# A change to a kernel

A Trainium2 kernel in Tile. Each change is traced through the code before it is run; then its result is given, and at the end why.

## The inputs

From the reference program:

~~~python
D_MODEL = 1024
BATCH = 1
SEQ = 256
DEPTH = 2
N_MIXERS = 2
N_A_LAYERS = (DEPTH + 1) // 2
N_B_LAYERS = DEPTH // 2
HGRN_EXPAND = 128
HGRN_HEADS = D_MODEL // HGRN_EXPAND
HGRN_FDIM = HGRN_HEADS * HGRN_EXPAND
HGRN_IDIM = D_MODEL // HGRN_HEADS
HGRN_CHUNK = 64
ATTN_HEADS = 8
ATTN_HEAD_DIM = D_MODEL // ATTN_HEADS
MOBA_BLOCK = 256
MOBA_TOPK = 3
MOBA_QCHUNK = 32
REL_BUCKETS = 32
REL_MAX_DISTANCE = 1024
D_FF = -(-(8 * D_MODEL) // (3 * 256)) * 256
RMS_EPS = 1e-6
kernel_name = "hgrn2_moba_interleaved_hybrid"
_drawn_inputs = setup_inputs
def setup_inputs(seed: int = 0) -> dict:
    key = jax.random.key(seed)
    ks = jax.random.split(key, 14)
    nrm = lambda k, shape, fan_in: jax.random.normal(k, shape, jnp.float32) * (fan_in ** -0.5)
    gain = lambda k, shape: 1.0 + 0.02 * jax.random.normal(k, shape, jnp.float32)
    return {
        "x": jax.random.normal(ks[0], (BATCH, SEQ, D_MODEL), jnp.float32),
        "norm_mix": gain(ks[1], (DEPTH, D_MODEL)),
        "norm_ffn": gain(ks[2], (DEPTH, D_MODEL)),
        "hgrn_w_in": nrm(ks[3], (N_A_LAYERS, D_MODEL, 2 * HGRN_FDIM + 2 * D_MODEL), D_MODEL),
        "hgrn_lb_logits": 1.0 + 0.1 * jax.random.normal(ks[4], (N_A_LAYERS + 1, HGRN_FDIM), jnp.float32),
        "hgrn_out_norm": gain(ks[5], (N_A_LAYERS, D_MODEL)),
        "hgrn_w_out": nrm(ks[6], (N_A_LAYERS, D_MODEL, D_MODEL), D_MODEL),
        "moba_w_in": nrm(ks[7], (N_B_LAYERS, D_MODEL, 3 * D_MODEL), D_MODEL),
        "moba_w_out": nrm(ks[8], (N_B_LAYERS, D_MODEL, D_MODEL), D_MODEL),
        "rel_bias_table": 0.5 * jax.random.normal(ks[9], (REL_BUCKETS, ATTN_HEADS), jnp.float32),
        "ffn_w13": nrm(ks[10], (DEPTH, D_MODEL, 2 * D_FF), D_MODEL),
        "ffn_w2": nrm(ks[11], (DEPTH, D_FF, D_MODEL), D_FF),
        "final_norm": gain(ks[12], (D_MODEL,)),
    }
def setup_inputs(seed=0):
    import zlib
    import numpy as np
    out = dict(_drawn_inputs(seed))
    spreads = {}
    factors = {'norm_mix': 3.82,
     'norm_ffn': 2.915,
     'hgrn_lb_logits': 6.041,
     'hgrn_out_norm': 4.554,
     'final_norm': 2.883}
    for name, (base, spread) in spreads.items():
        noise = np.random.default_rng([zlib.crc32(name.encode()), seed]).standard_normal(out[name].shape)
        drawn = base * np.exp(spread * noise) if base else spread * noise
        out[name] = __import__('jax').numpy.asarray(drawn.astype(out[name].dtype))
    for name, factor in factors.items():
        out[name] = (out[name] * factor).astype(out[name].dtype)
    return out
~~~

## The kernel

This version passes the check below. Parts that the changes do not touch are left out, as marked.

~~~python
from contextlib import ExitStack
import concourse.bass as bass
import concourse.tile as tile
from concourse import mybir
from concourse._compat import with_exitstack
from concourse.masks import make_identity
FT = mybir.dt.float32
FR = mybir.dt.float32r
I32 = mybir.dt.int32
U8 = mybir.dt.uint8
AF = mybir.ActivationFunctionType
OP = mybir.AluOpType
P = 128
S = 256
D = 1024
DFF = 2816
NH = 8
KT = D // P
FTN = DFF // P
EPS = 1e-6
SCALE = float(P) ** -0.5
MASKED = -1.0e30
MAGIC = 0x5F3759DF
CHUNK = 1024
SUB = 1024
FIRST = (512, 512, 512, 512)
LEVELS = (1, 2, 4, 8, 16)
BUCKET_STARTS = tuple(range(17)) + (21, 27, 35, 46, 59, 77, 99, 128, 166, 216)
def weight_plan():
    plan = []
    def token_major(name, c0):
        for k in range(KT - 2):
            for nh in range(2):
                plan.append((name, 0, k, c0 + 512 * nh, 512))
        for nh in range(2):
            for k in (KT - 2, KT - 1):
                plan.append((name, 0, k, c0 + 512 * nh, 512))
    def column(name, layer, c0, ks=range(KT)):
        for k in ks:
            plan.append((name, layer, k, c0, P))
    def rows(name, layer, k):
        for j in range(KT):
            plan.append((name, layer, k, P * j, P))
    def last_rows(name, layer, nk):
        for j in range(KT):
            column(name, layer, P * j, (nk - 2, nk - 1))
    def all_rows(name):
        for k in range(KT - 2):
            rows(name, 0, k)
        last_rows(name, 0, KT)
    def ffn(layer):
        for k in range(KT - 2):
            for j in range(4):
                plan.append(("ffn_w13", layer, k, P * j, P))
                plan.append(("ffn_w13", layer, k, DFF + P * j, P))
        for j in range(4):
            for half in range(2):
                column("ffn_w13", layer, half * DFF + P * j, (KT - 2, KT - 1))
        def w2(k):
            if layer == 0:
                rows("ffn_w2", layer, k)
            else:
                for nh in range(2):
                    plan.append(("ffn_w2", layer, k, 512 * nh, 512))
        for j in range(4, FTN):
            column("ffn_w13", layer, P * j)
            column("ffn_w13", layer, DFF + P * j)
            w2(j - 4)
        for k in range(FTN - 4, FTN - 2):
            w2(k)
        if layer == 0:
            last_rows("ffn_w2", layer, FTN)
        else:
            w2(FTN - 2)
            w2(FTN - 1)
    token_major("hgrn_w_in", 2 * D)
    for h in range(NH):
        column("hgrn_w_in", 0, D + P * h)
        column("hgrn_w_in", 0, P * h)
        column("hgrn_w_in", 0, 3 * D + P * h)
    all_rows("hgrn_w_out")
    ffn(0)
    token_major("moba_w_in", 2 * D)
    for h in range(NH):
        column("moba_w_in", 0, P * h)
        column("moba_w_in", 0, D + P * h)
    all_rows("moba_w_out")
    ffn(1)
    return plan
NCOLS = sum(p[4] for p in weight_plan())
NCHUNK = NCOLS // CHUNK
assert NCHUNK * CHUNK == NCOLS
class Buf:
    def __init__(self, ring):
        self.ring, self.tile, self.readers, self.writers, self.held = ring, None, [], [], False
    def __getitem__(self, i):
        return self.tile[i]
class Ring:
    def __init__(self, make, bufs):
        self.make, self.bufs, self.past = make, bufs, []
    def new(self, held=False):
        b = Buf(self)
        b.held = held
        return b
class Op:
    __slots__ = ("eng", "cost", "fn", "deps", "alloc", "due", "seq", "end", "nbytes", "early")
class Order:
    LAT = 130.0
    WINDOW = 450.0
    EARLY = 1500.0
    def __init__(self):
        self.clock = {"V": 0.0, "A": 0.0, "G": 0.0, "S": 0.0}
        self.now = 0.0
        self.tile = 0.0
        self.dma = 0.0
        self.wait = {"V": [], "A": [], "G": [], "S": [], "T": []}
        self.seq = 0
    def op(self, eng, cost, fn, reads=(), writes=(), alloc=(), due=0.0, nbytes=0, early=None):
        o = Op()
        o.early = self.EARLY if early is None else early
        o.eng, o.cost, o.fn, o.alloc, o.nbytes = eng, cost, fn, tuple(alloc), nbytes
        o.due, o.end, o.seq = self.tile + due, None, self.seq
        self.seq += 1
        deps = []
        for b in reads:
            deps += b.writers
        for b in writes:
            deps += b.readers
        o.deps = [d for d in dict.fromkeys(deps)]
        for b in reads:
            b.readers.append(o)
        for b in tuple(writes) + o.alloc:
            b.writers.append(o)
        self.wait[eng].append(o)
        return o
    def free_at(self, ring):
        if len(ring.past) < ring.bufs:
            return 0.0
        b = ring.past[-ring.bufs]
        if b.held:
            return None
        t = 0.0
        for u in b.readers + b.writers:
            if u.end is None:
                return None
            t = max(t, u.end)
        return t
    def ready(self, o):
        t = 0.0
        for d in o.deps:
            if d.end is None:
                return None
            t = max(t, d.end)
        for b in o.alloc:
            f = self.free_at(b.ring)
            if f is None:
                return None
            t = max(t, f)
        return t + self.LAT
# ... lines 160 to 175 left out
    def pick(self, eng, limit):
        best = None
        for o in self.wait[eng]:
            if best is not None and (o.due, o.seq) > (best[0].due, best[0].seq):
                continue
            t = self.ready(o)
            if t is not None and t <= limit - (o.early if eng == "T" else 0.0):
                best = (o, t)
        return best
# ... lines 185 to 200 left out
        for _ in range(20000):
# ... lines 202 to 212 left out
        raise RuntimeError([(o.eng, o.due, o.fn) for w in self.wait.values() for o in w][:20])
    def written(self, *bufs):
        def cond():
            t = 0.0
            for b in bufs:
                if not b.writers:
                    return None
                for w in b.writers:
                    if w.end is None:
                        return None
                    t = max(t, w.end)
            return t + self.LAT
        self.need(cond)
    def main(self, cost, tiles=0.0):
        self.now += cost
        self.tile += tiles
    def flush(self):
        while any(self.wait.values()):
            self.pump()
            self.now += 25.0
def cv(n, fast=False):
    return ((n / 2 if fast else n) + 66) / 0.96
def ca(n, ptr=0):
    return n / 1.2 + 93 + 93 * ptr
def cg(n):
    return 150 + 2.1 * n
def ct(n):
    return 4 * max(n, P) / 2.4 + 3
MM = 109.2
@with_exitstack
def hybrid_trunk(ctx: ExitStack, tc: tile.TileContext, wts, xT, par, gfin, tab, onehot, masks, out):
    nc = tc.nc
    V, A, G, T = nc.vector, nc.scalar, nc.gpsimd, nc.tensor
    ctx.enter_context(tc.manual_schedule())
    sb = ctx.enter_context(tc.tile_pool(name="sb", bufs=1))
    ps = ctx.enter_context(tc.tile_pool(name="ps", bufs=4, space=bass.MemoryType.PSUM))
    dr = ctx.enter_context(tc.tile_pool(name="dr", bufs=1, space=bass.MemoryType.DRAM))
    od = Order()
    rings = {}
    def ring(tag, shape, bufs, dt=FT):
        if tag not in rings:
            rings[tag] = Ring(lambda: sb.tile(shape, dt, name=tag, tag=tag, bufs=bufs), bufs)
        return rings[tag]
    def new(tag, shape, bufs=1, dt=FT, held=False):
        return ring(tag, shape, bufs, dt).new(held)
    def alias(tag, other, shape, dt=FT):
        o = rings[other]
        wide = [P, S + 48] if other in ("q1", "k1") else shape
        rings[tag] = Ring(lambda: sb.tile(wide, dt, name=tag, tag=other, bufs=o.bufs)[:, :shape[1]], o.bufs)
        rings[tag].past = o.past
    def lay_out():
        sb.tile([P, 96], FT, name="lead")
        for t in ("whi", "wlo"):
            ring(t, [P, SUB], NSUB, FR).make()
        sb.tile([P, 48], FT, name="gap")
# ... lines 268 to 270 left out
        for part in "qk":
            sb.tile([P, 16], FT, name=f"gap{part}1")
            rings[f"{part}1"] = Ring(lambda part=part: sb.tile([P, S + 48], FT, name=f"{part}1", tag=f"{part}1",
                                                              bufs=2)[:, :S], 2)
            rings[f"{part}1"].make()
            sb.tile([P, 16], FT, name=f"gap{part}2")
# ... lines 277 to 279 left out
    def fixed(tag, shape, dt=FT):
        b = new(tag, shape, 1, dt)
        b.tile = b.ring.make()
        return b
    for g in "AB":
        rings["ps" + g] = Ring(lambda g=g: ps.tile([P, 512], FT, name="ps" + g, tag=g, bufs=4), 4)
    def bank(g, held=False):
        return rings["ps" + g].new(held)
    def main_bank(g):
        b = bank(g, held=True)
        r = b.ring
        od.need(lambda: od.free_at(r))
        b.tile = r.make()
        r.past.append(b)
        return b
    class Mark:
        def __init__(self, end):
            self.end = end
    def wrote(b):
        b.writers = [Mark(od.now)]
    plan = weight_plan()
    RAW, NSUB = 6, 6
# ... lines 302 to 308 left out
    ws = {"piece": 0, "sub": 0, "col": 0, "made": 0}
# ... lines 310 to 326 left out
                od.op("V", cv(n, True), lambda h=h, r=r, n=n: V.tensor_copy(h[:, :n], r[:, :n]), reads=[r], alloc=[h],
                      due=due - 10)
# ... lines 329 to 331 left out
            od.op("V", cv(n), lambda h=h, lo=lo, r=r, o=o, n=n: V.tensor_tensor(
                lo[:, :n], r[:, o:o + n], h[:, :n].bitcast(FT), op=OP.subtract), reads=[r, h], alloc=[lo], due=due + .01)
            ws["made"] += 1
    class Piece:
        def __init__(self, i, c, n):
            self.i, self.c, self.n = i, c, n
        @property
        def hi(self):
            od.written(hi_b[self.i])
            return hi_b[self.i][:, self.c:self.c + self.n]
        @property
        def lo(self):
            od.written(lo_b[self.i])
            return lo_b[self.i][:, self.c:self.c + self.n]
    keep = {"from": None}
    def piece(name, layer, k, c0, n):
        assert plan[ws["piece"]] == (name, layer, k, c0, n), (plan[ws["piece"]], (name, layer, k, c0, n))
        ws["piece"] += 1
        if ws["col"] == subs[ws["sub"]][2]:
            ws["sub"] += 1
            ws["col"] = 0
            if keep["from"] is None:
                free_subs(ws["sub"])
        i, c = ws["sub"], ws["col"]
        make_subs(i + NSUB + 4)
        ws["col"] += n
        return Piece(i, c, n)
    def free_subs(upto):
        for j in range(max(0, upto - 12), upto):
            if hi_b[j].held:
                hi_b[j].held = lo_b[j].held = False
                hi_b[j].readers.append(Mark(od.now))
                lo_b[j].readers.append(Mark(od.now))
    def mm(o, a, b, start=False, stop=False):
        T.matmul(o, a, b, start=start, stop=stop, skip_group_check=True)
    class X:
        def __init__(self, tag, k, bufs=2):
            self.h = new(f"{tag}h{k}", [P, S], bufs, FR, held=True)
            self.l = new(f"{tag}l{k}", [P, S], bufs, FR, held=True)
        @property
        def hi(self):
            od.written(self.h)
            return self.h.tile
        @property
        def lo(self):
            od.written(self.l)
            return self.l.tile
        def free(self):
            for b in (self.h, self.l):
                b.held = False
                b.readers.append(Mark(od.now))
    def mm_w(o, w, x, start=False, stop=False):
        mm(o, w.hi, x.hi, start=start)
        od.main(MM)
        mm(o, w.lo, x.hi)
        od.main(MM)
        mm(o, w.hi, x.lo, stop=stop)
        od.main(MM, 1)
        od.pump()
    def mm_x(o, x, w, tt, start=False, stop=False, cost=2 * MM, tiles=2.0):
        c = slice(tt * P, tt * P + P)
        mm(o, x.hi[:, c], w.hi, start=start)
        od.main(cost, tiles / 3)
        mm(o, x.hi[:, c], w.lo)
        od.main(cost, tiles / 3)
        od.pump()
        mm(o, x.lo[:, c], w.hi, stop=stop)
        od.main(cost, tiles / 3)
        od.pump()
    warm = sb.tile([P, 1], FT, name="warm")
    V.memset(warm, 0.0)
    A.activation(warm, warm, AF.Copy)
    ones = sb.tile([P, 1], FT, name="ones")
    V.memset(ones, 1.0)
    mhalf = sb.tile([P, 2], FT, name="mhalf")
    V.memset(mhalf, -0.5)
    ident = sb.tile([P, P], FT, name="ident")
    make_identity(nc, ident)
    wb = main_bank("A")
    for _ in range(8):
        mm(wb[:, :P], ident, ident, start=True, stop=True)
    wb.held = False
    od.clock["A"] = 2900.0
    od.now = 1000.0
    pv = fixed("pv", [P, 8, KT])
    od.op("S", 60, lambda: A.dma_start(pv.tile, par), writes=[pv], nbytes=32768, due=-100)
    hT = sb.tile([P, KT, S], FT, name="hT")
# ... lines 419 to 423 left out
    NMK = 2 * P + 64 * 2 * len(LEVELS)
# ... lines 425 to 427 left out
    od.op("S", 60, lambda: nc.sync.dma_start(mk.tile, masks), writes=[mk], nbytes=NMK * P, due=65)
# ... lines 429 to 431 left out
    od.op("S", 60, lambda: nc.sync.dma_start(oh.tile, onehot), writes=[oh], nbytes=60000, due=100)
    od.op("S", 60, lambda: nc.sync.dma_start(tb[:32, :], tab), writes=[tb], nbytes=4000, due=100)
    gain = lambda i: pv[:, i, :]
    def split_x(x, k, g, due):
        hi, lo, h = x[k].h, x[k].l, hb[k]
        od.op("A", ca(S, 1), lambda: A.activation(hi.tile, hT[:, k, :], AF.Copy, scale=gain(g)[:, k:k + 1]),
              reads=[h, pv], alloc=[hi], due=due)
        od.op("V", 396, lambda: V.scalar_tensor_tensor(lo.tile, hT[:, k, :], gain(g)[:, k:k + 1], hi.tile.bitcast(FT),
                                                       op0=OP.mult, op1=OP.subtract),
              reads=[h, pv, hi], alloc=[lo], due=due + .1)
    class Stats:
        def __init__(self):
            self.acc = None
        def add(self, fn, n, bs, due):
            if self.acc is None:
                self.acc = a = new("sqacc", [P, 512], 2)
                od.op("A", ca(n), lambda: A.activation(a[:, :n], fn(), AF.Square), reads=bs, alloc=[a], due=due)
            else:
                a = self.acc
                s = new("sq", [P, 512], 2)
                od.op("A", ca(n), lambda: A.activation(s[:, :n], fn(), AF.Square), reads=bs, alloc=[s], due=due)
                od.op("V", cv(n), lambda: V.tensor_tensor(a[:, :n], a[:, :n], s[:, :n], op=OP.add),
                      reads=[s, a], writes=[a], due=due)
        def add_half(self, i, fn, bs, due):
            c = slice(i % 2 * S, i % 2 * S + S)
            if i % 2 == 0:
                self.part = new(*(("sqacc", [P, 512], 2) if self.acc is None else ("sq", [P, 512], 2)))
            s = self.part
            od.op("A", ca(S), lambda: A.activation(s[:, c], fn(), AF.Square), reads=bs if i % 2 == 0 else [*bs, s],
                  due=due, **(dict(alloc=[s]) if i % 2 == 0 else dict(writes=[s])))
            if i % 2 and self.acc is None:
                self.acc = s
            elif i % 2:
                a = self.acc
                od.op("V", cv(512), lambda: V.tensor_tensor(a.tile, a.tile, s.tile, op=OP.add), reads=[s, a], writes=[a],
                      due=due)
        def finish(self, g, due):
            a = self.acc
            b = bank(g)
            od.op("V", cv(S), lambda: V.tensor_tensor(a[:, :S], a[:, :S], a[:, S:], op=OP.add), reads=[a], writes=[a],
                  due=due)
            def sums():
                for tt in range(2):
                    mm(b[:, tt:tt + 1], a[:, tt * P:tt * P + P], ones, start=(tt == 0), stop=True)
            od.op("T", 430, sums, reads=[a], alloc=[b], due=due, early=700.0)
            v = new("nv", [P, 2], 2)
            od.op("V", 80, lambda: V.tensor_scalar(v.tile, b[:, :2], 1.0 / D, EPS, op0=OP.mult, op1=OP.add),
                  reads=[b], alloc=[v], due=due - 40)
            self.col = y = new("ny", [P, 2], 4)
            od.op("G", 500, lambda: G.tensor_tensor(y.tile, v.tile, mhalf, op=OP.pow), reads=[v], alloc=[y], due=due)
            c = bank(g)
            def spread():
                for tt in range(2):
                    T.transpose(c[:, tt * P:tt * P + P], y[:, tt:tt + 1].to_broadcast([P, P]), ident)
            od.op("T", 220, spread, reads=[y], alloc=[c], due=due, early=700.0)
            self.row = r = new("rrow", [P, S], 2)
            od.op("A", ca(S), lambda: A.activation(r.tile, c[:, :S], AF.Copy), reads=[c], alloc=[r], due=due - 40)
    def residual(i, b, x, g, stats, row, due):
        h2 = hT[:, 2 * i:2 * i + 2, :]
        flat = lambda: b[:, :].rearrange("p (j t) -> p j t", j=2)
        if row is not None:
            t = new("yt", [P, 2, S], 2)
            od.op("V", cv(512), lambda: V.tensor_tensor(t.tile, flat(), row.tile.unsqueeze(1).to_broadcast([P, 2, S]),
                                                        op=OP.mult), reads=[b, row], alloc=[t], due=due)
            od.op("V", cv(512), lambda: V.tensor_tensor(h2, t.tile, h2, op=OP.add), reads=[t], writes=hb[2 * i:2 * i + 2], due=due)
        else:
            od.op("V", cv(512), lambda: V.tensor_tensor(h2, flat(), h2, op=OP.add), reads=[b], writes=hb[2 * i:2 * i + 2], due=due)
        for k in (2 * i, 2 * i + 1):
            split_x(x, k, g, due)
        stats.add(lambda: h2.rearrange("p j t -> p (j t)"), 512, hb[2 * i:2 * i + 2], due + 8)
    def out_rows(name, layer, k, us, banks, nk, done):
        if k == nk - 2:
            return
        ks = (k - 1, k) if k == nk - 1 else (k,)
        for j in range(KT):
            b, s = banks[j // 2], (j % 2) * S
            for kk in ks:
                mm_w(b[:, s:s + S], piece(name, layer, kk, P * j, P), us[kk], start=(kk == 0 and j % 2 == 0),
                     stop=(kk == nk - 1))
            if k == nk - 1 and j % 2:
                wrote(b)
                done(j // 2)
                b.held = False
        for kk in ks:
            us[kk].free()
    def token_major(name, c0, x, g, evac):
        banks = [[main_bank(g) for _ in range(2)] for _ in range(2)]
        for k in range(KT - 2):
            for nh in range(2):
                w = piece(name, 0, k, c0 + 512 * nh, 512)
                for tt in range(2):
                    mm_x(banks[nh][tt][:, :], x[k], w, tt, start=(k == 0))
        for nh in range(2):
            keep["from"] = ws["sub"]
            w = [piece(name, 0, k, c0 + 512 * nh, 512) for k in (KT - 2, KT - 1)]
            for tt in range(2):
                b = banks[nh][tt]
                for n, k in enumerate((KT - 2, KT - 1)):
                    mm_x(b[:, :], x[k], w[n], tt, stop=(n == 1))
                wrote(b)
                evac(nh, tt, b)
                b.held = False
            keep["from"] = None
            free_subs(ws["sub"])
    def feature_major(name, layer, c0, x, g):
        b = main_bank(g)
        for k in range(KT):
            mm_w(b[:, :S], piece(name, layer, k, c0, P), x[k], start=(k == 0), stop=(k == KT - 1))
        wrote(b)
        b.held = False
        return b
    st0 = Stats()
    x0 = {k: X("x", k) for k in range(KT)}
    for k in range(KT):
        split_x(x0, k, 0, 8 * k - 5)
    for i in range(4):
        st0.add(lambda i=i: hT[:, 2 * i:2 * i + 2, :].rearrange("p j t -> p (j t)"), 512, hb[2 * i:2 * i + 2], 16 + 8 * i)
    st0.finish("A", 15)
    lbm, le, lb, oml = (fixed(n, [P, KT]) if n != "le" else fixed(n, [P, 2, KT]) for n in ("lbm", "le", "lb", "oml"))
    od.op("V", 80, lambda: V.tensor_tensor(lbm.tile, gain(5), gain(6), op=OP.max), reads=[pv], writes=[lbm], due=12)
    for i in range(2):
        od.op("V", 80, lambda i=i: V.tensor_tensor(le[:, i], gain(5 + i), lbm.tile, op=OP.subtract), reads=[lbm],
              writes=[le], due=12)
    od.op("A", 110, lambda: A.activation(le.tile, le.tile, AF.Exp), reads=[le], writes=[le], due=12)
    od.op("V", 80, lambda: V.tensor_tensor(lbm.tile, le[:, 0], le[:, 1], op=OP.add), reads=[le], writes=[lbm], due=30)
    od.op("V", 120, lambda: V.reciprocal(lbm.tile, lbm.tile), reads=[lbm], writes=[lbm], due=30)
    od.op("V", 80, lambda: V.tensor_tensor(lb.tile, le[:, 0], lbm.tile, op=OP.mult), reads=[le, lbm], writes=[lb], due=30)
    od.op("V", 80, lambda: V.tensor_scalar(oml.tile, lb.tile, -1.0, 1.0, op0=OP.mult, op1=OP.add), reads=[lb],
          writes=[oml], due=30)
    xs = {k: X("x", k) for k in range(KT)}
    def scaled_x(k):
        f = new("xsf", [P, S], 3)
        hi, lo = xs[k].h, xs[k].l
        due = 72 + 1.5 * k
        od.op("V", 396, lambda: V.scalar_tensor_tensor(f.tile, hT[:, k, :], gain(0)[:, k:k + 1], st0.row.tile,
                                                       op0=OP.mult, op1=OP.mult), reads=[st0.row, hb[k]],
              alloc=[f], due=due)
        od.op("A", ca(S), lambda: A.activation(hi.tile, f.tile, AF.Copy), reads=[f], alloc=[hi], due=due)
        od.op("V", cv(S), lambda: V.tensor_tensor(lo.tile, f.tile, hi.tile.bitcast(FT), op=OP.subtract),
              reads=[f, hi], alloc=[lo], due=due)
    for k in range(KT):
        scaled_x(k)
    ii = new("ii", [P, 2, D])
    ii.tile = ii.ring.make()
    ii.ring.past.append(ii)
    def evac_i(nh, tt, b):
        od.op("A", ca(512, 1), lambda: A.activation(ii[:, tt, 512 * nh:512 * nh + 512], b[:, :], AF.Copy,
                                                    scale=st0.col[:, tt:tt + 1]),
              reads=[b, st0.col], writes=[ii], due=4)
    token_major("hgrn_w_in", 2 * D, x0, "B", evac_i)
    pms = [fixed(f"pm{i}", [P, 3, P]) for i in range(2)]
    for t in pms:
        od.op("G", 300, lambda t=t: G.memset(t.tile, 0.0), writes=[t], due=0)
    us = {}
    sto = Stats()
    def normed(h, b, due):
        if h:
            return b, lambda: b[:, :S]
        t = new("xsf", [P, S], 3)
        od.op("V", cv(S), lambda: V.tensor_tensor(t.tile, b[:, :S], st0.row.tile, op=OP.mult), reads=[b, st0.row],
              alloc=[t], due=due)
        return t, lambda: t.tile
    class Core:
        def __init__(self, h):
            self.h = h
            self.f = new("ff", [P, S], 2)
            self.so = new("so", [P, S], 3)
            self.Q = {m: new(f"q{m}", [P, S], 2) for m in (1, 2, 4, 8, 16, 32, 64)}
            self.K = {m: new(f"k{m}", [P, S], 2) for m in (1, 2, 4, 8, 16, 32, 64)}
            self.tot = {1: self.f}
        def forget(self, b):
            h, f = self.h, self.f
            b, src = normed(h, b, 6)
            sg = new("sgf", [P, S], 2)
            od.op("A", ca(S), lambda: A.activation(sg.tile, src(), AF.Sigmoid), reads=[b], alloc=[sg], due=6)
            od.op("A", ca(S, 2), lambda: A.activation(f.tile, sg.tile, AF.Identity, scale=oml[:, h:h + 1],
                                                      bias=lb[:, h:h + 1]), reads=[sg, oml, lb], alloc=[f], due=6)
            k1 = self.K[1]
            od.op("A", ca(S), lambda: A.activation(k1.tile, f.tile, AF.Identity, scale=-1.0, bias=1.0), reads=[f],
                  alloc=[k1], due=7)
            for m in (1, 2, 4, 8, 16, 32):
                a, t = self.tot[m], new(f"tot{2 * m}", [P, S // (2 * m)], 2)
                self.tot[2 * m] = t
                def prod(a=a, t=t):
                    v = a.tile.rearrange("p (b z) -> p b z", z=2)
                    G.tensor_tensor(t.tile, v[:, :, 0], v[:, :, 1], op=OP.mult)
                od.op("G", cg(S // (2 * m)), prod, reads=[a], alloc=[t], due=8)
        def query(self, b):
            f, q1 = self.f, self.Q[1]
            b, src = normed(self.h, b, 6)
            sg = new("sgq", [P, S], 3)
            self.mov = mov = new("mov", [P, 2, 192], 2)
            two = lambda t: t.rearrange("p (a t) -> p a t", a=2)
            od.op("A", ca(S), lambda: A.activation(sg.tile, src(), AF.Sigmoid), reads=[b], alloc=[sg], due=6)
            od.op("V", cv(S), lambda: V.tensor_tensor(mov[:, :, :P], two(src()), two(sg.tile), op=OP.mult),
                  reads=[b, sg], alloc=[mov], due=6)
            od.op("V", cv(S), lambda: V.tensor_tensor(two(q1.tile), mov[:, :, :P], two(f.tile), op=OP.mult),
                  reads=[mov, f], alloc=[q1], due=7)
            od.op("A", ca(P), lambda: A.activation(
                mov[:, :, P:], q1.tile.rearrange("p (a t z) -> p a t z", a=2, z=2)[:, :, :, 1], AF.Copy),
                reads=[q1], writes=[mov], due=8)
            for n, m in enumerate((1, 2, 4, 8, 16, 32, 64)):
                self.step(m, 9 + 3 * n)
            self.scores(30)
        def gate(self, b):
            so = self.so
            b, src = normed(self.h, b, 12)
            od.op("A", ca(S), lambda: A.activation(so.tile, src(), AF.Sigmoid), reads=[b], alloc=[so], due=12)
        def step(self, m, due):
            Q, K, tot = self.Q, self.K, self.tot[m]
            nb = S // (2 * m)
            if m < 64:
                q, qn, k, kn = Q[m], Q[2 * m], K[m], K[2 * m]
                v4 = lambda t: t.tile.rearrange("p (b z m) -> p b z m", z=2, m=m)
                bc = lambda z: tot.tile.rearrange("p (b z) -> p b z", z=2)[:, :, z:z + 1].to_broadcast([P, nb, m])
                od.op("V", cv(P), lambda: V.tensor_tensor(v4(qn)[:, :, 1], v4(q)[:, :, 1], bc(0), op=OP.mult),
                      reads=[q, tot], alloc=[qn], due=due)
                od.op("V", cv(P), lambda: V.tensor_tensor(v4(kn)[:, :, 0], v4(k)[:, :, 0], bc(1), op=OP.mult),
                      reads=[k, tot], alloc=[kn], due=due)
                o = od.op("A", ca(P), lambda: A.activation(v4(qn)[:, :, 0], v4(q)[:, :, 0], AF.Copy), reads=[q],
                          writes=[qn], due=due + .1)
                o.deps.append(qn.writers[0])
                o = od.op("A", ca(P), lambda: A.activation(v4(kn)[:, :, 1], v4(k)[:, :, 1], AF.Copy), reads=[k],
                          writes=[kn], due=due + .1)
                o.deps.append(kn.writers[0])
                if m == 32:
                    v2 = lambda t: t.tile.rearrange("p (a x) -> p a x", a=2)
                    od.op("A", ca(64), lambda: A.activation(v2(k)[:, :, 96:128], v2(kn)[:, :, 0:32], AF.Copy), reads=[kn],
                          writes=[k], due=due + .2)
                    od.op("A", ca(P), lambda: A.activation(
                        q.tile.rearrange("p (a y z x) -> p a y z x", a=2, y=2, z=2)[:, :, :, 0],
                        v2(qn)[:, :, 64:128].rearrange("p a (y x) -> p a y x", y=2), AF.Copy), reads=[qn], writes=[q],
                        due=due + .2)
                return
            self.q128, self.k128 = q, k = new("q128", [P, P], 2), new("k128", [P, P], 2)
            Q, K = Q[64], K[64]
            def last():
                A.activation(q[:, 64:], Q[:, 192:], AF.Copy, scale=tot[:, 2:3])
                A.activation(q[:, :64], Q[:, P:192], AF.Copy)
                A.activation(k[:, :64], K[:, :64], AF.Copy, scale=tot[:, 1:2])
                A.activation(k[:, 64:], K[:, 64:P], AF.Copy)
            od.op("A", 4 * ca(64) + 186, last, reads=[Q, K, tot], alloc=[q, k], due=due)
        def scores(self, due):
            h, Q, K, mov = self.h, self.Q, self.K, self.mov
            pm = pms[h % 2]
            moff = {m: 2 * P + P * i for i, m in enumerate(LEVELS)}
            def take(b, c, m, stride=64):
                dst = pm.tile.rearrange("p a (b z m) -> p a b z m", z=2, m=m)
                src = b[:, c:c + 2 * stride].rearrange("p (a x) -> p a x", a=2)[:, :, stride - 64:]
                src = src.rearrange("p a (b m) -> p a b m", m=m)
                msk = mk[:, moff[m]:moff[m] + P].rearrange("p (a b m) -> p a b m", a=2, m=m)
                r = P - m
                V.copy_predicated(dst[:r, 0:3:2, :, 1], msk[:r], src[:r])
            def level(b, c, m):
                o = Q[m].tile.rearrange("p (a b z m) -> p a b z m", a=2, z=2, m=m)[:, :, :, 1]
                for a in range(2):
                    mm(b[:P - m, c + 64 * a:c + 64 * a + 64], K[m][:, a * P:a * P + P - m], o[:, a], start=True, stop=True)
            b0 = bank("A")
            def s0():
                for a in range(2):
                    mm(b0[:, 192 * a:192 * a + 192], K[1][:, a * P:a * P + P], mov[:, a], start=(a == 0), stop=True)
            od.op("T", 2 * ct(192), s0, reads=[K[1], mov], alloc=[b0], due=due)
            def s0e():
                v = b0[:, :384].rearrange("p (a x) -> p a x", a=2)
                V.copy_predicated(pm[:, 0:3:2, :], mk[:, :2 * P].rearrange("p (a x) -> p a x", a=2), v[:, :, :P])
            od.op("V", cv(S), s0e, reads=[b0, mk], writes=[pm], due=due)
            od.op("V", cv(P), lambda: take(b0, 0, 1, 192), reads=[b0, mk], writes=[pm], due=due)
            for m in (2, 8):
                b = bank("A")
                o1 = od.op("T", 2 * ct(64), lambda b=b, m=m: level(b, 0, m), reads=[K[m], Q[m]], alloc=[b], due=due)
                o2 = od.op("T", 2 * ct(64), lambda b=b, m=m: level(b, P, 2 * m), reads=[K[2 * m], Q[2 * m]], writes=[b],
                           due=due)
                o2.deps.append(o1)
                for i in range(2):
                    od.op("V", cv(P), lambda b=b, m=m, i=i: take(b, P * i, m << i), reads=[b, mk], writes=[pm], due=due)
            b3 = bank("A")
            def both():
                for a in range(2):
                    c = slice(a * P, a * P + P)
                    mm(b3[:, c], K[32][:, c], Q[32][:, c], start=True, stop=True)
            o2 = od.op("T", 2 * ct(P), both, reads=[K[32], Q[32]], alloc=[b3], due=due)
            o3 = od.op("T", ct(P), lambda: mm(b3[:, 2 * P:3 * P], self.k128.tile, self.q128.tile, start=True, stop=True),
                       reads=[self.k128, self.q128], writes=[b3], due=due)
            o3.deps.append(o2)
            def far():
                v = b3[:, :2 * P].rearrange("p (a x) -> p a x", a=2)
                w = b3[:, :2 * P].rearrange("p (a y z x) -> p a y z x", a=2, y=2, z=2)[:, :, :, 0]
                to = pm[:, 0:3:2, 64:128].rearrange("p a (y x) -> p a y x", y=2)
                A.activation(pm[0:32, 0:3:2, 32:64], v[0:32, :, 32:64], AF.Copy)
                A.activation(pm[64:96, 0:3:2, 96:128], v[64:96, :, 96:128], AF.Copy)
                A.activation(to[32:64], w[32:64], AF.Copy)
                A.activation(to[0:32], w[96:128], AF.Copy)
                A.activation(pm[:, 1, :], b3[:, 2 * P:3 * P], AF.Copy)
            od.op("A", 680, far, reads=[b3], writes=[pm], due=due)
            b4 = bank("A")
            hs = slice(h * P, h * P + P)
            def values():
                mm(b4[:, :S], ii[:, 0, hs], pm[:, 0:2, :].rearrange("p a t -> p (a t)"), start=True)
                mm(b4[:, P:S], ii[:, 1, hs], pm[:, 2, :], stop=True)
            od.op("T", ct(S) + ct(P), values, reads=[ii, pm], alloc=[b4], due=due)
            self.b4 = b4
        def result(self):
            h, so, b4 = self.h, self.so, self.b4
            due = 30
            us[h] = X("x", h)
            hi, lo = us[h].h, us[h].l
            u = new("u", [P, S], 3)
            od.op("V", 396, lambda: V.scalar_tensor_tensor(u.tile, b4[:, :S], gain(4)[:, h:h + 1], so.tile, op0=OP.mult,
                                                           op1=OP.mult), reads=[b4, so], alloc=[u], due=due)
            sto.add_half(h, lambda: b4[:, :S], [b4], due)
            od.op("A", ca(S), lambda: A.activation(hi.tile, u.tile, AF.Copy), reads=[u], alloc=[hi], due=due)
            od.op("V", cv(S), lambda: V.tensor_tensor(lo.tile, u.tile, hi.tile.bitcast(FT), op=OP.subtract),
                  reads=[u, hi], alloc=[lo], due=due)
    for h in range(NH):
        c = Core(h)
        xx = xs if h else x0
        c.forget(feature_major("hgrn_w_in", 0, D + P * h, xx, "B"))
        c.query(feature_major("hgrn_w_in", 0, P * h, xx, "B"))
        c.gate(feature_major("hgrn_w_in", 0, 3 * D + P * h, xx, "B"))
        c.result()
        if h == 0:
            for k in range(KT):
                x0[k].free()
    for k in range(KT):
        xs[k].free()
    sto.finish("A", 40)
    ring("yt", [P, 2, S], 2)
    for n, m in enumerate((1, 2, 4, 8, 16, 32, 64)):
        alias(f"hh{n}", f"q{m}", [P, S], FR)
        alias(f"hl{n}", f"k{m}", [P, S], FR)
    alias("lg", "mov", [P, 2, 192])
    alias("pt", "sq", [P, 512])
    x1 = {k: X("x", k) for k in range(KT)}
    st1 = Stats()
    banks = [main_bank("B") for _ in range(4)]
    for k in range(KT):
        out_rows("hgrn_w_out", 0, k, us, banks, KT, lambda i: residual(i, banks[i], x1, 2, st1, sto.row, 4 * i))
    st1.finish("B", 30)
    REP = 16
    scr = dr.tile([P, 384], FT, name="scr")
    scr_b = Buf(None)
    e = new("be", [P, 384])
    eb = bank("B")
    tbr = new("tbr", [33, P])
    od.op("A", ca(P), lambda: A.activation(tbr.tile.rearrange("b (h r) -> b h r", r=REP),
                                           tb.tile.unsqueeze(2).to_broadcast([33, NH, REP]), AF.Copy),
          reads=[tb], alloc=[tbr], due=80)
    od.op("T", ct(384), lambda: mm(eb[:, :384], tbr.tile, oh.tile, start=True, stop=True), reads=[tbr, oh], alloc=[eb], due=80)
    od.op("A", ca(384), lambda: A.activation(e.tile, eb[:, :384], AF.Copy), reads=[eb], alloc=[e], due=80)
    od.op("G", 1000, lambda: G.dma_start(scr, e.tile), reads=[e], writes=[scr_b], nbytes=196608, due=80)
    for a in range(P // REP):
        od.op("G", 1000, lambda a=a: G.dma_start(
            bt[REP * a:REP * a + REP, :].rearrange("p (h s) -> p h s", h=NH),
            bass.AP(tensor=scr.tensor, offset=scr.offset + 127 - REP * a, ap=[[383, REP], [REP * 384, NH], [1, S]])),
            reads=[scr_b], writes=[bt], nbytes=131072, due=90)
    def swiglu(layer, x, stats, gu, down):
        hs = {}
        def hidden(j, b):
            gs = new("sgq", [P, S], 3)
            sg = new("u", [P, S], 3)
            due = 6
            od.op("V", cv(S), lambda: V.tensor_tensor(gs.tile, b[:, :S], stats.row.tile, op=OP.mult),
                  reads=[b, stats.row], alloc=[gs], due=due)
            od.op("A", ca(S), lambda: A.activation(sg.tile, gs.tile, AF.Sigmoid), reads=[gs], alloc=[sg], due=due)
            od.op("V", cv(S), lambda: V.tensor_tensor(gs.tile, gs.tile, sg.tile, op=OP.mult), reads=[sg], writes=[gs], due=due)
            od.op("V", cv(S), lambda: V.tensor_tensor(sg.tile, b[:, S:], gs.tile, op=OP.mult), reads=[b, gs], writes=[sg],
                  due=due)
            x = X("h", j % 7)
            hi, lo = x.h, x.l
            od.op("A", ca(S), lambda: A.activation(hi.tile, sg.tile, AF.Copy), reads=[sg], alloc=[hi], due=due + 6)
            od.op("V", cv(S), lambda: V.tensor_tensor(lo.tile, sg.tile, hi.tile.bitcast(FT), op=OP.subtract),
                  reads=[sg, hi], alloc=[lo], due=due + 6)
# ... lines 804 to 848 left out
    acc = {}
    def down0(k, hs, last=False):
        if not acc:
            acc[0] = [main_bank("B") for _ in range(4)]
        for kk in range(k, FTN if last else k + 1):
            out_rows("ffn_w2", 0, kk, hs, acc[0], FTN, lambda i: residual(i, acc[0][i], x2, 1, st2, st1.row, 4 * i))
# ... lines 855 to 869 left out
                o = od.op("V", cv(P) + 60, lambda w=w, c=c: V.scalar_tensor_tensor(
                    w[:, P:], b[:, c], st2.col[:, 0:1], w[:, :P].bitcast(FT), op0=OP.mult, op1=OP.subtract),
                    reads=[b, st2.col, w], writes=[w], due=4)
# ... lines 873 to 877 left out
    def attend(h, qb, kb):
# ... lines 879 to 881 left out
        od.op("V", 396, lambda: V.scalar_tensor_tensor(q.tile, qb[:, :S], SCALE, st2.row.tile, op0=OP.mult, op1=OP.mult),
              reads=[qb, st2.row], alloc=[q], due=2)
        od.op("V", cv(S), lambda: V.tensor_tensor(k.tile, kb[:, :S], st2.row.tile, op=OP.mult), reads=[kb, st2.row],
              alloc=[k], due=4)
        od.op("A", ca(S), lambda: A.activation(kh.tile, k.tile, AF.Copy), reads=[k], alloc=[kh], due=5)
        od.op("A", ca(P), lambda: A.activation(qs[:, :P], q[:, P:], AF.Copy), reads=[q], alloc=[qs], due=5)
        od.op("V", cv(P), lambda: V.tensor_tensor(qs[:, P:], q[:, P:], qs[:, :P].bitcast(FT), op=OP.subtract),
              reads=[q, qs], writes=[qs], due=5)
        od.op("V", cv(S), lambda: V.tensor_tensor(kl.tile, k.tile, kh.tile.bitcast(FT), op=OP.subtract),
              reads=[k, kh], alloc=[kl], due=5)
# ... lines 892 to 896 left out
        b = bank("B")
        def scores():
            mm(b[:, :P], q[:, :P], k[:, :P], start=True, stop=True)
            mm(b[:, P:384], qs[:, :P], kh.tile)
            mm(b[:, P:384], qs[:, P:], kh.tile)
            mm(b[:, P:384], qs[:, :P], kl.tile, stop=True)
        od.op("T", ct(P) + 3 * MM, scores, reads=[q, k, qs, kh, kl], alloc=[b], due=8)
        def logits():
            for tt, c, hc in parts:
                V.tensor_tensor_reduce(lg(c), b[:, c], bt[:, hc], 1.0, -3.0e38, OP.add, OP.max, mx[:, tt:tt + 1])
            V.tensor_scalar(mx.tile, mx.tile, -1.0, None, op0=OP.mult)
        od.op("V", cv(P) + cv(S) + 200, logits, reads=[b, bt], alloc=[lgb, mx], due=10)
        def exps():
            for tt, c, _ in parts:
                A.activation(lg(c), lg(c), AF.Exp, bias=mx[:, tt:tt + 1], accum_out=sm[:, tt:tt + 1])
        od.op("A", 1000, exps, reads=[lgb, mx], writes=[lgb], alloc=[sm], due=12)
        def norm():
            V.reciprocal(sm.tile, sm.tile)
            for tt, c, _ in parts:
                V.tensor_scalar(lg(c), lg(c), sm[:, tt:tt + 1], None, op0=OP.mult)
        od.op("V", 500, norm, reads=[lgb, sm], writes=[lgb], due=14)
        b2 = bank("B")
        def flip():
            for i in range(3):
                T.transpose(b2[:, i * P:i * P + P], lg(slice(i * P, i * P + P)), ident)
        od.op("T", 330, flip, reads=[lgb], alloc=[b2], due=16)
        od.op("A", ca(S), lambda: A.activation(ph.tile, b2[:, :S], AF.Copy), reads=[b2], alloc=[ph], due=18)
        od.op("A", ca(P), lambda: A.activation(pt(slice(0, P)), b2[:, S:384], AF.Copy), reads=[b2], alloc=[ptb], due=18)
        od.op("V", cv(S), lambda: V.tensor_tensor(pl.tile, b2[:, :S], ph.tile.bitcast(FT), op=OP.subtract),
              reads=[b2, ph], alloc=[pl], due=18)
        b3 = bank("B")
        def values():
            w = vsplit[h]
            mm(b3[:, :S], w[:, :P], ph.tile, start=True)
            mm(b3[:, :S], w[:, P:], ph.tile)
            mm(b3[:, :S], w[:, :P], pl.tile)
            mm(b3[:, P:S], vv[:, 1, hs], pt(slice(0, P)), stop=True)
# ... lines 934 to 936 left out
        od.op("A", ca(S), lambda: A.activation(hi.tile, b3[:, :S], AF.Copy), reads=[b3], alloc=[hi], due=22)
        od.op("V", cv(S), lambda: V.tensor_tensor(lo.tile, b3[:, :S], hi.tile.bitcast(FT), op=OP.subtract),
              reads=[b3, hi], alloc=[lo], due=22)
# ... lines 940 to 953 left out
    od.op("S", 60, lambda: A.dma_start(gf.tile, gfin.to_broadcast([P, D])), writes=[bt], nbytes=524288, due=60)
    od.op("A", ca(D), lambda: A.activation(gf.tile, gf.tile, AF.Copy, scale=-(float(D) ** 0.5) / 2), reads=[bt],
          writes=[gf], due=100)
    ht = new("ii", [P, 2, D])
    def flip_h(tt, half):
        b = bank("B")
        def turn():
            for i in range(4):
                T.transpose(b[:, i * P:i * P + P], hT[:, 4 * half + i, tt * P:tt * P + P], ident)
        od.op("T", 450, turn, reads=hb, alloc=[b], due=100)
        al = dict(alloc=[ht]) if (tt, half) == (0, 0) else dict(writes=[ht])
        o = od.op("A", ca(512), lambda: A.activation(ht[:, tt, 512 * half:512 * half + 512], b[:, :], AF.Copy),
                  reads=[b], due=100 + tt + half, **al)
        if o.alloc == ():
            o.deps.append(ht.writers[0])
# ... lines 969 to 971 left out
    FIN = ((0, 0, 512), (1, 0, 512))
    class Final:
        def __init__(self, tt):
            self.tt = tt
            self.y = new("raw", [P, SUB], RAW)
            self.g = new("raw", [P, SUB], RAW)
            self.s = new("fs", [P, 3], 2)
# ... lines 979 to 984 left out
            def add():
                V.scalar_tensor_tensor(y[:, c], b[:, o:o + n], st3.col[:, tt:tt + 1], ht[:, tt, c], op0=OP.mult, op1=OP.add)
# ... lines 987 to 994 left out
        def end(self):
# ... lines 996 to 999 left out
            def total():
                V.tensor_scalar(w[:, :1], s[:, :1], s[:, 1:2], D * EPS, op0=OP.add, op1=OP.add)
            od.op("V", 80, total, reads=[s], alloc=[w], due=due)
            od.op("A", 100, lambda: A.activation(a.tile, w[:, :1], AF.Sqrt), reads=[w], alloc=[a], due=due)
            od.op("V", 110, lambda: V.reciprocal(z.tile, a.tile), reads=[a], alloc=[z], due=due)
            def better():
                V.scalar_tensor_tensor(a.tile, z.tile, w[:, :1], z.tile, op0=OP.mult, op1=OP.mult)
                V.scalar_tensor_tensor(z.tile, a.tile, -3.0, z.tile, op0=OP.add, op1=OP.mult)
            od.op("V", 330, better, reads=[w, z, a], writes=[z, a], due=due)
            for i, (nh, o, n) in enumerate(FIN):
                c = slice(512 * nh + o, 512 * nh + o + n)
                if i == 0:
                    od.op("A", ca(n, 1), lambda c=c: A.activation(y[:, c], self.g[:, c], AF.Copy, scale=z.tile),
                          reads=[z, self.g], writes=[y], due=due)
# ... lines 1014 to 1017 left out
                od.op("S", 60, lambda c2=c2, e=(A, nc.sync)[i]: e.dma_start(out[tt * P:tt * P + P, c2], y[:, c2]),
                      reads=[y], nbytes=262144, due=due)
    def down1(k, hs, last=False):
        if not acc1:
            acc1[0] = [[main_bank("A") for _ in range(2)] for _ in range(2)]
# ... lines 1023 to 1047 left out
def _constants():
# ... lines 1049 to 1057 left out
    m = [np.tile(np.eye(P, dtype=np.float32), (1, 2))]
    for lv in LEVELS:
        t = np.arange(P).reshape(-1, 2, lv)[:, 1].reshape(1, -1)
        ok = ((s // (2 * lv)) == (t // (2 * lv))) & ((s // lv) % 2 == 0)
        m.append(np.tile(ok.astype(np.float32), (1, 2)))
    return onehot, np.concatenate(m, axis=1).astype(np.uint8)
def kernel(**inputs):
# ... lines 1065 to 1080 left out
    aps = [nc.dram_tensor(n, v.shape, mybir.dt.from_np(v.dtype), kind="ExternalInput").ap() for n, v in arrays.items()]
    aps.append(nc.dram_tensor("out_0_dram", (S, D), FT, kind="ExternalOutput").ap())
# ... lines 1083 to 1087 left out
~~~

## The check

Each version is built for the chip and then run in the instruction-level simulator with its race detector on. The run must end, and the outputs must be finite and agree with the reference within bounds. A version can fail by a data race, a semaphore race, a deadlock, NaN or inf, wrong values, a read of memory that it has not written, or a refusal by the build. The simulator fills memory that was never written with NaN and refuses most reads of bytes that still belong to an earlier tile. Tile gives a tile its slot at its first write; tiles of one tag take their slots in the order in which the code first writes them, while other ready work may be reordered; a deadlock over slots is found when the kernel is built. The race detector takes semaphore waits and drains, with what follows from them, as order. Queue order serves between TensorE's matmuls and transposes, except in the row-tile case below; on another engine it does not order a compute instruction's write after an earlier compute instruction's read, whatever the distance. It also counts as data races, when nothing orders them, two engines on one PSUM bank and 32-partition quadrant, reads included; two matmuls from different row tiles of one tiling mode into one bank and quadrant; and two Pool instructions in which different Q7 cores both read or both write the same 16 partitions, the cores being counted from each operand's start partition. A wait on an engine's compute instruction covers its earlier compute instructions. Most reads of SBUF or PSUM bytes last written under another tensor's name are refused, padding included.

## Change 1, to the kernel above

~~~diff
--- before.py
+++ after.py
@@ -26,6 +26,23 @@
 FIRST = (512, 512, 512, 512)
 LEVELS = (1, 2, 4, 8, 16)
 BUCKET_STARTS = tuple(range(17)) + (21, 27, 35, 46, 59, 77, 99, 128, 166, 216)
+EARLY_HEADS = 2
+def opening():
+    wide = [(2 * D + 512 * n, 512) for n in range(2)]
+    narrow = [(o + P * h, P) for h in range(EARLY_HEADS) for o in (D, 0, 3 * D)]
+    plan, at = [], 0
+    for k in range(KT - 2):
+        todo = [list(wide), list(narrow)]
+        while todo[0] or todo[1]:
+            room = CHUNK - at
+            some = todo[1] if todo[1] and (not todo[0] or room < 512 or (room < CHUNK and room % 512)) else todo[0]
+            c, n = some.pop(0)
+            plan.append(("hgrn_w_in", 0, k, c, n))
+            at = (at + n) % CHUNK
+    for c, n in narrow + wide:
+        for k in (KT - 2, KT - 1):
+            plan.append(("hgrn_w_in", 0, k, c, n))
+    return plan
 def weight_plan():
     plan = []
     def token_major(name, c0):
@@ -73,8 +90,8 @@
         else:
             w2(FTN - 2)
             w2(FTN - 1)
-    token_major("hgrn_w_in", 2 * D)
-    for h in range(NH):
+    plan.extend(opening())
+    for h in range(EARLY_HEADS, NH):
         column("hgrn_w_in", 0, D + P * h)
         column("hgrn_w_in", 0, P * h)
         column("hgrn_w_in", 0, 3 * D + P * h)
@@ -479,13 +496,12 @@
                   reads=[b], alloc=[v], due=due - 40)
             self.col = y = new("ny", [P, 2], 4)
             od.op("G", 500, lambda: G.tensor_tensor(y.tile, v.tile, mhalf, op=OP.pow), reads=[v], alloc=[y], due=due)
-            c = bank(g)
             def spread():
                 for tt in range(2):
-                    T.transpose(c[:, tt * P:tt * P + P], y[:, tt:tt + 1].to_broadcast([P, P]), ident)
-            od.op("T", 220, spread, reads=[y], alloc=[c], due=due, early=700.0)
+                    T.transpose(b[:, S + tt * P:S + tt * P + P], y[:, tt:tt + 1].to_broadcast([P, P]), ident)
+            od.op("T", 220, spread, reads=[y], writes=[b], due=due, early=700.0)
             self.row = r = new("rrow", [P, S], 2)
-            od.op("A", ca(S), lambda: A.activation(r.tile, c[:, :S], AF.Copy), reads=[c], alloc=[r], due=due - 40)
+            od.op("A", ca(S), lambda: A.activation(r.tile, b[:, S:], AF.Copy), reads=[b], alloc=[r], due=due - 40)
     def residual(i, b, x, g, stats, row, due):
         h2 = hT[:, 2 * i:2 * i + 2, :]
         flat = lambda: b[:, :].rearrange("p (j t) -> p j t", j=2)
@@ -562,7 +578,7 @@
     def scaled_x(k):
         f = new("xsf", [P, S], 3)
         hi, lo = xs[k].h, xs[k].l
-        due = 72 + 1.5 * k
+        due = 84 + 1.5 * k - od.tile
         od.op("V", 396, lambda: V.scalar_tensor_tensor(f.tile, hT[:, k, :], gain(0)[:, k:k + 1], st0.row.tile,
                                                        op0=OP.mult, op1=OP.mult), reads=[st0.row, hb[k]],
               alloc=[f], due=due)
@@ -578,17 +594,63 @@
         od.op("A", ca(512, 1), lambda: A.activation(ii[:, tt, 512 * nh:512 * nh + 512], b[:, :], AF.Copy,
                                                     scale=st0.col[:, tt:tt + 1]),
               reads=[b, st0.col], writes=[ii], due=4)
-    token_major("hgrn_w_in", 2 * D, x0, "B", evac_i)
+    wides = {2 * D + 512 * n: [main_bank("B") for _ in range(2)] for n in range(2)}
+    cols = [o + P * h for h in range(EARLY_HEADS) for o in (D, 0, 3 * D)]
+    halves = [main_bank("A") for _ in range(len(cols) // 2)]
+    spots = {c: (halves[i // 2], i % 2 * S) for i, c in enumerate(cols)}
+    for _, _, k, c, n in opening()[:-2 * (len(cols) + 2)]:
+        w = piece("hgrn_w_in", 0, k, c, n)
+        if n == 512:
+            for tt in range(2):
+                mm_x(wides[c][tt][:, :], x0[k], w, tt, start=(k == 0))
+        else:
+            b, o = spots[c]
+            mm_w(b[:, o:o + S], w, x0[k], start=(k == 0 and o == 0))
+    cores = {}
+    def finished(i):
+        h, what = i // 3, i % 3
+        b, o = spots[cols[i]]
+        if what == 0:
+            cores[h] = Core(h)
+        v = View(b, o)
+        (cores[h].forget, cores[h].query, cores[h].gate)[what](v)
+    def close():
+        for i, c in enumerate(cols):
+            b, o = spots[c]
+            for k in (KT - 2, KT - 1):
+                mm_w(b[:, o:o + S], piece("hgrn_w_in", 0, k, c, P), x0[k], stop=(k == KT - 1))
+            if o:
+                wrote(b)
+                finished(i - 1)
+                finished(i)
+                b.held = False
+        for nh in range(2):
+            c = 2 * D + 512 * nh
+            keep["from"] = ws["sub"]
+            w = [piece("hgrn_w_in", 0, k, c, 512) for k in (KT - 2, KT - 1)]
+            for tt in range(2):
+                b = wides[c][tt]
+                for n, k in enumerate((KT - 2, KT - 1)):
+                    mm_x(b[:, :], x0[k], w[n], tt, stop=(n == 1))
+                wrote(b)
+                evac_i(nh, tt, b)
+                b.held = False
+            keep["from"] = None
+            free_subs(ws["sub"])
     pms = [fixed(f"pm{i}", [P, 3, P]) for i in range(2)]
     for t in pms:
         od.op("G", 300, lambda t=t: G.memset(t.tile, 0.0), writes=[t], due=0)
     us = {}
     sto = Stats()
+    class View:
+        def __init__(self, b, o):
+            self.b, self.o = b, o
     def normed(h, b, due):
-        if h:
+        if h >= EARLY_HEADS:
             return b, lambda: b[:, :S]
+        b, o = b.b, b.o
         t = new("xsf", [P, S], 3)
-        od.op("V", cv(S), lambda: V.tensor_tensor(t.tile, b[:, :S], st0.row.tile, op=OP.mult), reads=[b, st0.row],
+        od.op("V", cv(S), lambda: V.tensor_tensor(t.tile, b[:, o:o + S], st0.row.tile, op=OP.mult), reads=[b, st0.row],
               alloc=[t], due=due)
         return t, lambda: t.tile
     class Core:
@@ -742,16 +804,17 @@
             od.op("A", ca(S), lambda: A.activation(hi.tile, u.tile, AF.Copy), reads=[u], alloc=[hi], due=due)
             od.op("V", cv(S), lambda: V.tensor_tensor(lo.tile, u.tile, hi.tile.bitcast(FT), op=OP.subtract),
                   reads=[u, hi], alloc=[lo], due=due)
-    for h in range(NH):
+    close()
+    for k in range(KT):
+        x0[k].free()
+    for h in range(EARLY_HEADS):
+        cores[h].result()
+    for h in range(EARLY_HEADS, NH):
         c = Core(h)
-        xx = xs if h else x0
-        c.forget(feature_major("hgrn_w_in", 0, D + P * h, xx, "B"))
-        c.query(feature_major("hgrn_w_in", 0, P * h, xx, "B"))
-        c.gate(feature_major("hgrn_w_in", 0, 3 * D + P * h, xx, "B"))
+        c.forget(feature_major("hgrn_w_in", 0, D + P * h, xs, "B"))
+        c.query(feature_major("hgrn_w_in", 0, P * h, xs, "B"))
+        c.gate(feature_major("hgrn_w_in", 0, 3 * D + P * h, xs, "B"))
         c.result()
-        if h == 0:
-            for k in range(KT):
-                x0[k].free()
     for k in range(KT):
         xs[k].free()
     sto.finish("A", 40)
~~~

### Trace

1. Hunks in order.
 (a) `EARLY_HEADS`, `opening()`: a new interleaved weight order, 512-wide V pieces with six 128-wide pieces per k, packed into 1024-column chunks.
 (b) `weight_plan` uses it; later heads start at 2.
 (c) `Stats.finish`: the row broadcast goes into columns 256..511 of bank `b` instead of a second bank `c`.
 (d) `scaled_x` due values.
 (e) The `token_major` call is replaced by `wides` (4 B banks), `halves` (3 A banks), an interleaved loop, `finished` and `close`.
 (f) `View` and `normed` with an offset.
 (g) `close()`, then the x0 frees, then `result()` for heads 0 and 1, then heads 2..7.

2. Do pieces straddle a chunk, or a 512-column sub from `FIRST`?
 - k=0: wide 0..512, wide 512..1024, six narrow, so at=768.
 - k=1: room is 256, so two narrow (at=0), two wide (at=0), four narrow (at=512).
 - k=2: two wide (at=512), six narrow (at=256).
 - k=3: room 768, 768%512=256, so two narrow (at=512), two wide (at=512), four narrow (at=0).
 - k=4 and 5 repeat k=0 and 1, ending at 512.
 - Tail: twelve narrow bring it to 0, then four wide are aligned.
 The first four 512-column subs end at wide, wide, four narrow, and two narrow plus two of k=1. All boundaries hold. The total is 8*(1024+768), the same columns as before, so the `NCOLS` assert stands.

3. Does the consumer follow the plan? `opening()[:-2 * (len(cols) + 2)]` drops 2*8=16 entries, exactly the tail of (6+2)*2. `close` takes narrow columns with k=6,7 and then the wide ones with k=6,7, the same order. The assert in `piece` is met.

4. Two groups share one A bank: is the second cleared? `start=(k == 0 and o == 0)`. For columns 0 and 1, column 0 at k=0 clears the bank's bits; column 1, at offset 256, comes later in `narrow`, finds its bits clear and overwrites. The Trainium skill's PSUM page allows `first_mm` only on the first matmul of the bank with disjoint columns. No other start falls in that bank before `close`. Sound.

5. Bank counts. B: 4 held of 4. A: `wb`, three halves and the single bank of `finish`, over 4 slots. `wb.held = False` lets the remaining one take its slot. After that an A request needs `past[-4]`, a half, released at i=1, 3, 5 once its readers end. The main loop asks for no A bank while it holds them, so no cycle here.

6. `finish` in one bank: `sums` writes columns 0 and 1, V reads them into `v`, `spread` has `writes=[b]`, which takes `b.readers` (the V op) as a dependency, and also needs `y`. The transposes write columns 256..511, where nothing accumulates. The A copy reads `b[:, S:]`, 256 columns. ScalarE reading PSUM is legal. Closed.

7. Names: `Core`, `View`, `pms`, `us` and `sto` are bound before `close()` runs. `normed` with h<2 reads `b.b` and the offset, and returns a scaled SBUF tile, so `query` and `gate` get the right 256 columns. For h=0: i=1 gives forget and query. i=3 gives gate of head 0 and forget of head 1. i=5 gives query and gate of head 1. Each core has its `f` before its query. Closed.

8. Who writes `ii` before head 0's and head 1's values read it? In `close` the first loop calls `finished(1)` after column 1, so `cores[0].query` runs, whose last line is `self.scores(30)`. That registers
 `od.op("T", ct(S) + ct(P), values, reads=[ii, pm], alloc=[b4], due=due)`.
 `Order.op` builds dependencies at registration: `for b in reads: deps += b.writers`. At that moment `ii` came from `new`, then `ii.ring.make()` and `ii.ring.past.append(ii)`; its `writers` list is empty, since its only writers are the ops of `evac_i`, and `evac_i` is called in the second loop of `close`, after all six columns. Head 1's query at i=5 is in the same place. So neither `values` has a dependency on `ii`'s data.

9. Does some later line restore the order? `evac_i` registers with `writes=[ii]`, and `op` does `for b in writes: deps += b.readers`. `ii.readers` by then holds the two `values` ops. The evacuation therefore waits until both `values` ops have been issued. The relation is inverted on every timing: `values` first, `evac_i` after. Formerly `token_major(...)` registered all four evacuations before any head, which supplied the order.

10. Can `values` really be issued without the evacuation? Its other needs are `pm` (memset, predicated copies, `far`) and an A bank. Head 0 and head 1 fit the two-slot rings of q, k, tot and mov. The A banks are released as in step 5. `result()` comes after `close` and has x0 freed for `us`. Nothing in that chain reads `ii`, so the helper's order does not stall; `main_bank("B")` for head 2 waits for the `wides` readers, the evacuations, which run after the two `values`. Lines of `pump` and `need` are left out, but `ready` demands every dependency's `end`, so no choice among ready ops can reverse this.

11. What the issued code does: `mm(b4[:, :S], ii[:, 0, hs], ...)` with hs 0..128 stands in program order before any `A.activation(ii[...])`. The semaphores that Tile emits order the later write after this read; they cannot supply data. The stationary operand is a tile that nothing has written. That is a read of never written memory, NaN in the simulator; if it were let through, NaN would follow into `b4` and `u`. Finding: a certain read of unwritten SBUF.

12. Another suspicion: `b4` of head 0 is not held, and its readers appear only in `result()`, now after head 1's query. The fourth A request after it, head 1's `b3`, may see `free_at` satisfied once `values` ended, with no reader registered yet. That would put a new tile's write ahead of an older tile's reads. It depends on whether the chain for head 1 reaches `b3` during the wide tail, so it is only possible.

13. Weighing: weight order, banks, bits and `finish` hold. The `ii` inversion is certain on every schedule and ranks first; the `b4` slot reuse is only possible. The forecast is failure by reading `ii` before it is written; a refusal or a deadlock reported by the build at that same read, or NaN, is the smaller alternative.

Verdict before the run: it reads memory that it has not written, or goes out of bounds (chance of passing: 4 in 100).

### Result

The version read memory that it had not written, or went out of bounds.

~~~text
RuntimeError: Attempt to read data for sbuf tensor ii_135 (id: 20) accessed memory that's uninitialized
~~~

## Trying a fix

Steps 8 to 11 found this fault: the message's tensor `ii_135` is the tile `ii`, read by `values`. Both early heads' `values` can be registered after the four `evac_i` ops. Registering it in `result()` supplies that and also closes the `b4` gap of step 12.

~~~diff
--- before.py
+++ after.py
@@ -786,4 +786,6 @@
                 A.activation(pm[:, 1, :], b3[:, 2 * P:3 * P], AF.Copy)
             od.op("A", 680, far, reads=[b3], writes=[pm], due=due)
+        def result(self):
+            h, so, pm = self.h, self.so, pms[self.h % 2]
             b4 = bank("A")
             hs = slice(h * P, h * P + P)
@@ -791,8 +793,5 @@
                 mm(b4[:, :S], ii[:, 0, hs], pm[:, 0:2, :].rearrange("p a t -> p (a t)"), start=True)
                 mm(b4[:, P:S], ii[:, 1, hs], pm[:, 2, :], stop=True)
-            od.op("T", ct(S) + ct(P), values, reads=[ii, pm], alloc=[b4], due=due)
-            self.b4 = b4
-        def result(self):
-            h, so, b4 = self.h, self.so, self.b4
+            od.op("T", ct(S) + ct(P), values, reads=[ii, pm], alloc=[b4], due=22)
             due = 30
             us[h] = X("x", h)
~~~

`close()` registers all four writers of `ii` before any `result()`, so `values` depends on them and they no longer depend on it. Each `pm` reader still precedes head h+2's writes, and the readers of `b4` are registered beside its producer. No tile or bank is added. Issue order changes for all heads, and the interleaved opening may hide a second fault, likely in the unprinted scheduling lines. A pass is more likely than not. Chance of passing: 77 in 100.

The patched version passed the check.

The run bears out that registering `values` after `evac_i` removes the fault; the patched version was not run on a chip. The patch cures the fault. For heads 2 to 7, which did not have it, `values` is now registered only after the gate projection, so it can no longer be issued during that projection. The projection advances `od.tile` by eight, so for these heads the due value of 22 names the same point as the former 30; whether their issue order changes at all is not shown. Closing step 12's `b4` gap follows from the code, but no run tested it alone. The run showed no second fault; placing one in unprinted lines was a guess.

## Why change 1 failed

The rule comes from the code: `Order.op` gathers dependencies at registration (`for b in reads: deps += b.writers`), so a reader that is registered before its writer gets no dependency on it, and a writer that names the buffer in `writes` is put behind the reader. Before the change, `token_major(..., evac_i)` registered all four evacuations before any head.

A chip would be harmed: the matmuls would read whatever those bytes hold, and no semaphore can put a later write before an earlier read, so heads 0 and 1 would come out wrong (not run).

The trace in hindsight. The forecast was right. Steps 8 and 9 decided it, and they hold. The recount agrees: 16 tail entries, 8*(1024+768) columns, four B banks, and head 1's `b3` as the fourth A request after head 0's `b4`. Step 10 leans on the left-out `pump` and `need` and says so; step 5's bank order rests on `need` too. The result settles that a read of `ii` comes before its write. The message is that of the simulator's check of reads, and a deadlock over slots is found when the kernel is built, so this version had no slot deadlock; whether the order doubted in step 12 occurred, the message does not show. In the patched version that doubt falls away by the code, since one call of `result()` registers `values` and at once the readers of `b4`.

To carry over. When a change moves work earlier in a kernel whose helper takes dependencies from the writers registered so far, check for every moved read that its writer's registering call still comes first, or that the dependency is added by hand. Otherwise nothing holds the read back, and a write named in `writes` is ordered after it.
